# A change to a kernel

A Trainium2 kernel in Tile. Each change is traced through the code before it is run; then its result is given, and at the end why.

## The inputs

From the reference program:

~~~python
D_MODEL = 1024
BATCH = 1
SEQ = 256
DEPTH = 1
ML_HEADS = 4
ML_DQK = 128
ML_DV = 256
CONV_K = 4
RET_HEADS = 4
RET_DQK = 128
RET_DV = 256
ROPE_BASE = 10000.0
CHUNK = 128
N_EXPERTS = 32
TOP_K = 4
D_EXPERT = D_MODEL
SWIGLU_LIMIT = 7.0
SWIGLU_ALPHA = 1.702
EXPERT_BLOCK = 256
EPS = 1e-5
ML_QK_W = ML_HEADS * ML_DQK
ML_V_W = ML_HEADS * ML_DV
RET_QK_W = RET_HEADS * RET_DQK
RET_V_W = RET_HEADS * RET_DV
IN_SIZES = (2 * ML_QK_W, ML_V_W, ML_V_W, 2 * ML_HEADS, RET_QK_W, RET_QK_W, RET_V_W, RET_V_W, D_MODEL, D_MODEL)
D_IN = sum(IN_SIZES)
kernel_name = "hybrid_mlstm_retention_moe_adaln"
_drawn_inputs = setup_inputs
def setup_inputs(seed: int = 0) -> dict:
    key = jax.random.key(seed)
    ks = jax.random.split(key, 24)
    D, L, E, F = D_MODEL, DEPTH, N_EXPERTS, D_EXPERT
    nrm = lambda k, shape, s: jax.random.normal(k, shape, jnp.float32) * s
    x = nrm(ks[0], (BATCH, SEQ, D), 1.0)
    c = nrm(ks[1], (BATCH, D), 1.0)
    offsets = jax.random.randint(ks[2], (BATCH, 1), 0, 1024, dtype=jnp.int32)
    positions = offsets + jnp.arange(SEQ, dtype=jnp.int32)[None, :]
    b_i = -1.0 + nrm(ks[8], (L, ML_HEADS), 0.1)
    b_f = jnp.linspace(3.0, 6.0, ML_HEADS, dtype=jnp.float32)[None, :] + nrm(ks[9], (L, ML_HEADS), 0.1)
    return {
        "x": x,
        "c": c,
        "positions": positions,
        "w_ada": nrm(ks[3], (L, D, 6 * D), 0.5 * D ** -0.5),
        "b_ada": nrm(ks[4], (L, 6 * D), 0.02),
        "norm_mix_g": 1.0 + nrm(ks[5], (L, D), 0.02),
        "w_in": nrm(ks[6], (L, D, D_IN), D ** -0.5),
        "conv_w": nrm(ks[7], (L, CONV_K, 2 * ML_QK_W), CONV_K ** -0.5),
        "conv_b": nrm(ks[10], (L, 2 * ML_QK_W), 0.02),
        "b_if": jnp.concatenate([b_i, b_f], axis=-1),
        "ml_norm_g": 1.0 + nrm(ks[11], (L, ML_V_W), 0.02),
        "ret_norm_g": 1.0 + nrm(ks[12], (L, RET_V_W), 0.02),
        "w_branch_ml": nrm(ks[13], (L, ML_V_W, D), ML_V_W ** -0.5),
        "w_branch_ret": nrm(ks[14], (L, RET_V_W, D), RET_V_W ** -0.5),
        "w_out": nrm(ks[15], (L, D, D), D ** -0.5),
        "norm_ffn_g": 1.0 + nrm(ks[16], (L, D), 0.02),
        "w_router": nrm(ks[17], (L, D, E), D ** -0.5),
        "b_router": nrm(ks[18], (L, E), 0.01),
        "w_gate_up": nrm(ks[19], (L, E, D, 2 * F), D ** -0.5),
        "b_gate_up": nrm(ks[20], (L, E, 2 * F), 0.02),
        "w_down": nrm(ks[21], (L, E, F, D), F ** -0.5),
        "b_down": nrm(ks[22], (L, E, D), 0.02),
        "norm_final_g": 1.0 + nrm(ks[23], (D,), 0.02),
    }
def setup_inputs(seed=0):
    import zlib
    import numpy as np
    out = dict(_drawn_inputs(seed))
    spreads = {}
    factors = {'norm_mix_g': 7.214,
     'conv_b': 64.0,
     'ml_norm_g': 64.0,
     'ret_norm_g': 8.0,
     'norm_ffn_g': 13.699,
     'b_router': 28.898,
     'b_gate_up': 31.96,
     'b_down': 64.0,
     'norm_final_g': 8.572,
     'conv_w': 4.174}
    for name, (base, spread) in spreads.items():
        noise = np.random.default_rng([zlib.crc32(name.encode()), seed]).standard_normal(out[name].shape)
        drawn = base * np.exp(spread * noise) if base else spread * noise
        out[name] = __import__('jax').numpy.asarray(drawn.astype(out[name].dtype))
    for name, factor in factors.items():
        out[name] = (out[name] * factor).astype(out[name].dtype)
    return out
~~~

## The kernel

This version passes the check below. Parts that the changes do not touch are left out, as marked.

~~~python
import math
from contextlib import ExitStack
import numpy as np
import concourse.bass as bass
import concourse.tile as tile
from concourse import mybir
from concourse.bass import ds
from concourse._compat import with_exitstack
F32 = mybir.dt.float32
F32R = mybir.dt.float32r
BF16 = mybir.dt.bfloat16
I32 = mybir.dt.int32
U32 = mybir.dt.uint32
AF = mybir.ActivationFunctionType
OP = mybir.AluOpType
AX = mybir.AxisListType
PSUM = bass.MemoryType.PSUM
D = 1024
T = 256
# ... lines 20 to 22 left out
E = 32
K = 4
CAP = 64
EPS = 1e-5
QS = DK ** -0.5
BIG = 3.0e38
ALPHA = 1.702
LIMIT = 7.0
TAIL = ((0, 256), (256, 384), (384, 512))
def const_a(c):
    p = np.arange(128)
    ident = np.eye(128, dtype=np.float32)
# ... lines 35 to 41 stand in the diff
    rel = s[None, :] - s[:, None]
    causal = np.where(rel >= 0, 0.0, -1e30)
    decay = np.where(rel[:, None, :] >= 0, np.exp(lg[None, :, None] * np.maximum(rel, 0.0)[:, None, :]), 0.0) * QS
    kdec = np.exp(lg[None, :] * (127.0 - s)[:, None]) * QS
    qdec = np.broadcast_to(np.exp(lg[:, None] * (s + 1.0)[None, :])[None], (128, H, 128))
    inv = np.broadcast_to(10000.0 ** (-np.arange(64) / 64.0), (128, 64))
    parts = [causal, decay.reshape(128, -1), kdec, qdec.reshape(128, -1), inv]
    return np.ascontiguousarray(np.concatenate(parts, axis=1).astype(np.float32))
def rsqrt(nc, dst, v, t):
# ... lines 51 to 54 left out
    nc.vector.tensor_scalar(t, t, -0.5, 1.5, op0=OP.mult, op1=OP.add)
    nc.vector.tensor_mul(dst, dst, t)
class Weight:
    def __init__(self, tiles, dim=1):
        self.tiles, self.dim = tiles, dim
    def __getitem__(self, at):
        at = list(at) + [slice(None)] * (3 - len(at))
        i = at[self.dim]
        size = (8, 512)[self.dim - 1] // 2
        n, off = divmod(i if isinstance(i, int) else i.start, size)
        at[self.dim] = off if isinstance(i, int) else slice(off, off + i.stop - i.start)
        assert isinstance(i, int) or off + i.stop - i.start <= size
        return self.tiles[n][tuple(at)]
class Pieces:
    def __init__(self, tiles, cuts):
        self.tiles, self.cuts = tiles, cuts
    def __getitem__(self, at):
        _, k, cs = at
        n, off = divmod(8 * cs.start, 2048)
        width = cs.stop - cs.start
        assert (cs.start, cs.stop) in self.cuts and off + 8 * width <= 2048
        off += k * width
        return self.tiles[n].rearrange("p a b -> p (a b)")[:, off:off + width]
@with_exitstack
def block(ctx, tc, I, out, dbg=None):
    nc = tc.nc
    pe, dve, act, pool, sp = nc.tensor, nc.vector, nc.scalar, nc.gpsimd, nc.sync
    dbg = dbg or (lambda name, ap: None)
    cst = ctx.enter_context(tc.tile_pool(name="cst", bufs=1))
    big = ctx.enter_context(tc.tile_pool(name="big", bufs=1))
    def sb(pool_, shape, name, dt=F32, tag=None, bufs=None):
        return pool_.tile(shape, dt, name=name, tag=tag or name, bufs=bufs)
    def f32v(ap):
        return ap.bitcast(F32)
# ... lines 89 to 95 left out
    def place(tags, name, dim=1, pool_=big, cuts=((0, 512),)):
# ... lines 97 to 101 left out
        tiles = [region(tag, half, name + h, pool_=pool_) for tag, h in zip(tags, "ab")]
        return Weight(tiles, dim) if len(cuts) == 1 else Pieces(tiles, cuts)
    def oldest():
        return sorted(ready, key=lambda t: (ready[t], t))[:2]
    def flat(t):
        return t.rearrange("p a b -> p (a b)")
    def wslot(src, name, dim=1):
        w = place(oldest(), name, dim)
        for i, t in enumerate(w.tiles):
# ... lines 111 to 120 stand in the diff
    posm = sb(cst, [128, 2, E], "posm")
    lg = sb(cst, [128, 2, E + 4], "lg")
    pool.memset(lg, BIG)
    negm = sb(cst, [128, 2], "negm")
    mask = sb(cst, [128, 2, E], "mask", BF16)
    wm = sb(cst, [128, 2, E], "wm")
    wmT = sb(cst, [E, T], "wmT")
    rc = sb(cst, [128, 2], "rc")
    cols = sb(cst, [128, 128], "cols")
    nb = sb(cst, [1, E + 1], "nb", I32)
    fsc = sb(cst, [128, 8], "fsc")
    fsh = sb(cst, [128, 8], "fsh")
    gf = sb(cst, [128, D], "gf")
    ss = sb(cst, [128, 6, 2], "ss")
    blocks_of = lambda name: (lambda *i: (lambda h: I[name][(*i, h)]))
    ada, win = blocks_of("ada"), blocks_of("win")
    BADA, GMIX, GFFN, CW, CB, GML, GRET, GFIN = 0, 48, 56, 64, 96, 104, 112, 120
    def row_of(col8, dst, name, psum):
        for hf in range(2):
            p = psum(f"{name}{hf}")
            for q in range(4):
                k = hf * 4 + q
                pe.transpose(p[:, q * 128:(q + 1) * 128], col8[:, k:k + 1].to_broadcast([128, 128]), ident)
            act.activation(dst[:, hf * 512:(hf + 1) * 512], p, AF.Copy)
    ps = ctx.enter_context(tc.tile_pool(name="ps", bufs=2, space=PSUM))
    mm, tr, at = (lambda name, tag=tag, bufs=bufs: ps.tile([128, 512], F32, name=name, tag=tag, bufs=bufs)
                  for tag, bufs in (("mm", 4), ("tr", 2), ("at", 2)))
    def row_sum(row, z):
# ... lines 149 to 161 stand in the diff
        wt = mctx.enter_context(tc.tile_pool(name="wt", bufs=4))
        y = region("U6a", [128, 2, D], "y")
        U6b = region("U6b", [128, 2048], "U6b")
        ring = [0]
        def t2(name):
            ring[0] += 1
            i = ring[0] % 3 * 512
            return U6b[:, i:i + 512]
        wada = {}
        def load_ada(j, tag, q):
            if j not in wada:
                wada[j] = place(["U2a", "U1b"] if j == 1 else [tag + "a", tag + "b"], f"wada{j}", 2)
            for i in range(2):
                cs = slice(i * 1024, (i + 1) * 1024)
                sp.dma_start(flat(wada[j].tiles[q])[:, cs], ada(j)(q)[:, cs])
        wfirst = [place([f"W{z}a", f"W{z}b"], f"wfirst{z}") for z in range(3)]
        def load_first(z, s):
            h, cs = s // 2, slice(s % 2 * 1024, (s % 2 + 1) * 1024)
            sp.dma_start(flat(wfirst[z].tiles[h])[:, cs], win(z)(h)[:, cs])
        sp.dma_start(ca, I["const_a"])
# ... lines 182 to 185 left out
        sp.dma_start(rv, I["rows"])
        for t in range(2):
            sp.dma_start(x[:, t], I["x"][0, t * 128:(t + 1) * 128])
# ... lines 189 to 201 left out
        for i, z in enumerate((3, 0, 1, 2)):
# ... lines 203 to 207 left out
        def ada_cols(j, part, rhs, c0=0, n=4):
            p2 = tr(f"adac{j}{c0}")
            for q in range(n):
                pe.matmul(p2[:, q:q + 1], part[:, q * 128:(q + 1) * 128], rhs, start=True, stop=True)
            i = 4 * j + c0
            dve.tensor_add(mod[:, i:i + n], p2[:, :n], cols[:, BADA + i:BADA + i + n])
        def ada_mm(j, tag, q):
            p = tr(f"ada{j}{q}")
# ... lines 216 to 220 left out
            part = t2(f"part{j}{q}")
            dve.tensor_copy(part[:, :128], p[:, :128])
            act.activation(part[:, 128:256], p[:, 128:256], AF.Copy)
            return lambda: ada_cols(j, part, quad, 2 * q, 2)
        def row_seed(dst, off):
            pool.memset(dst, 0.0)
            sp.dma_start(dst[0:1], I["b_ada"][:, off:off + D])
        def ada_dve(js):
            for j in js:
                w = wslot(ada(j), f"wada{j}")
                row = {4: gm, 5: gm, 10: gf, 11: gf}.get(j)
                if row is not None:
                    part = row[:, (j % 2) * 512:(j % 2 + 1) * 512]
                else:
                    part = U6b[:, 1536:2048]
                for k in range(8):
                    if k or row is not None:
                        dve.scalar_tensor_tensor(part, w[:, k], csil[:, k:k + 1], part, op0=OP.mult, op1=OP.add)
# ... lines 239 to 276 left out
        def products1(o, k, part, a, i=0):
# ... lines 278 to 283 left out
        def products(o, w, name, a, row=None, cs=slice(0, 512)):
            n = cs.stop - cs.start
            per = 512 // n
            for q in range(0, 8, per):
# ... lines 288 to 290 left out
                part = split(wq, f"{name}q{q}")
# ... lines 292 to 298 left out
        def productsT(o, k, part):
            wh, wl = part
            for b in range(4):
                dst = o[b // 2][:, (b % 2) * 256:(b % 2 + 1) * 256]
                cs = slice(b * 128, (b + 1) * 128)
# ... lines 304 to 318 left out
        def modulated(k):
            hf = hfs[k % 3]
# ... lines 321 to 342 left out
        held = {}
# ... lines 344 to 358 left out
        def conv(z):
            cv = {}
            def taps(b):
                o = oqk[z]
                src = o[b // 2][:, (b % 2) * 256:(b % 2 + 1) * 256]
                return z * 4 + b, src, lambda j: cols[:, CW + j * 8 + z * 4 + b:CW + j * 8 + z * 4 + b + 1]
            for b in range(6):
                if b < 4:
                    c8, src, tap = taps(b)
# ... lines 368 to 371 left out
                if 0 < b < 5:
                    c8, src, tap = taps(b - 1)
# ... lines 374 to 377 left out
        def gate_weights():
            step = lambda part, q: wifs[:, part, q * 32:q * 32 + 288].rearrange("p (k c) -> p k c", c=36)[:, :, 0:4]
# ... lines 380 to 413 left out
        def gates():
# ... lines 415 to 435 left out
            for c in range(2):
                cs = slice(c * 128, (c + 1) * 128)
# ... lines 438 to 459 left out
        def weights_of_scores():
# ... lines 461 to 483 left out
            for c in range(2):
                cs = slice(c * 128, (c + 1) * 128)
# ... lines 486 to 526 left out
        def projections():
            names = ("v1", "rqk0", "rqk1", "rv0")
            parts = {}
# ... lines 530 to 543 left out
        with tc.manual_schedule(engines=engines):
# ... lines 545 to 593 left out
            for s in range(4):
# ... lines 595 to 609 left out
                else:
                    p2.append(split(wv0[:, ks[1]:ks[1] + 1], f"v0q{ks[1]}"))
# ... lines 612 to 621 left out
        with tc.manual_schedule(engines={pe.engine}):
            held["wv1"] = wslot(win(3), "v1")
            sp.dma_start(cb, I["const_b"])
            for z in range(2):
                held[f"wrqk{z}"] = wslot(win(6 + z), f"rqk{z}")
            held["wrv0"] = wslot(win(8), "rv0")
# ... lines 628 to 645 left out
        gm = sb(m, [128, D], "gm")
        row_seed(gm, 2 * D)
        def layernorm(src, name, den):
            st = sb(m, [128, 8, 6], f"st{name}", tag="st")
            mv = sb(m, [128, 8, 2], f"mv{name}", tag="mv")
            for c in range(2):
                for h in range(H):
                    dve.bn_stats(st[:, c * 4 + h], src[:, c, h, :DV])
                    dve.bn_aggr(mv[:, c * 4 + h], st[:, c * 4 + h])
            sc = sb(m, [128, 8], f"sc{name}", tag="lnsc")
            if den is not None:
# ... lines 657 to 659 left out
                dve.tensor_scalar(sc, r2, EPS, None, op0=OP.add)
            else:
                dve.tensor_scalar(sc, mv[:, :, 1], EPS, None, op0=OP.add)
# ... lines 663 to 667 left out
            for c in range(2):
                for h in range(H):
                    i = c * 4 + h
                    dve.tensor_scalar(src[:, c, h, :DV], src[:, c, h, :DV], mv[:, i, 0:1], sc[:, i:i + 1],
# ... lines 672 to 676 left out
        dv = nS[:, :, :, DV]
        dve.tensor_scalar(den, dv, -1.0, None, op0=OP.mult)
        dve.tensor_tensor(den, den, dv, op=OP.max)
        dve.tensor_tensor(den, den, gc[:, :, 64:68], op=OP.max)
        den = den.rearrange("p c h -> p (c h)")
        dve.reciprocal(den, den)
        layernorm(nS, "m", den)
        brow = sb(m2, [128, E], "brow")
# ... lines 685 to 691 stand in the diff
                act.activation(rvv[:, t, z * 512:(z + 1) * 512], o[t], AF.Copy)
            some(5)
        rqT, rkT = (U3a[:, z * 1024:(z + 1) * 1024].rearrange("p (t h j) -> p t h j", t=2, h=H) for z in range(2))
        rqd, rkd = qi, kw
        for t in range(2):
            for z, dst in ((0, rqT), (1, rkT)):
                p = tr(f"rT{z}{t}")
                for h in range(H):
                    pe.transpose(p[:, h * 128:(h + 1) * 128], rqk[z][:, t, h], ident)
                act.activation(dst[:, t].rearrange("p h j -> p (h j)"), p, AF.Copy)
        dve.tensor_mul(rqd.rearrange("p h j -> p (h j)"), rqT[:, 1].rearrange("p h j -> p (h j)"), qdec)
        dve.tensor_tensor(rkd, rk[:, 0], kdec.rearrange("p (h o) -> p h o", o=1).to_broadcast([128, H, 128]), op=OP.mult)
        for c in range(2):
            p = at(f"RS{c}")
# ... lines 706 to 709 left out
        for hp in range(2):
            p = at(f"Rs{hp}")
# ... lines 712 to 714 left out
            act.activation(Rs[:, 2 * hp:2 * hp + 2].rearrange("p h d -> p (h d)"), p, AF.Copy)
        rS = U4a[:, 0:2048].rearrange("p (c h d) -> p c h d", c=2, h=H)
        for c in range(2):
            for hp in range(2):
                p = at(f"rnum{c}{hp}")
# ... lines 720 to 725 left out
                act.activation(rS[:, c, 2 * hp:2 * hp + 2].rearrange("p h d -> p (h d)"), p, AF.Copy)
# ... lines 727 to 729 left out
        def gated(src, off, func, name):
            for z in range(2):
                o = proj1(win(off + z), f"{name}{z}", hh)
                for t in range(2):
                    s = t2(f"sg{name}{z}{t}")
                    act.activation(s, o[t], func)
                    for q in range(2):
                        d = src[:, t, 2 * z + q, :DV]
                        dve.tensor_mul(d, d, s[:, q * DV:(q + 1) * DV])
                some(6)
        def transposed(yHL, src, gcol, name, ks=range(4)):
            yH, yL = yHL
            for k2 in ks:
                p = tr(f"yT{name}{k2}")
                for q in range(2):
                    for t in range(2):
                        pe.transpose(p[:, q * 256 + t * 128:q * 256 + (t + 1) * 128], src(t, k2 * 2 + q), ident)
                if gcol is None:
                    pv = p.rearrange("p (q j) -> p q j", q=2)
                    act.activation(yH[:, 2 * k2:2 * k2 + 2], pv, AF.Copy)
                    dve.tensor_sub(yL[:, 2 * k2:2 * k2 + 2], pv, f32v(yH[:, 2 * k2:2 * k2 + 2]))
                else:
                    for q in range(2):
                        k = k2 * 2 + q
                        pq = p[:, q * 256:(q + 1) * 256]
                        g = cols[:, gcol + k:gcol + k + 1]
                        act.activation(yH[:, k], pq, AF.Copy, scale=g)
# ... lines 757 to 765 left out
        yy = [region("U3" + h, [128, 8, T], "ym" + h, F32R) for h in "ab"]
# ... lines 767 to 784 left out
        for z in range(2):
            row_sum(gm, z)
        dve.scalar_tensor_tensor(fsc, mod[:, 32:40], 1.0, cols[:, GFFN:GFFN + 8], op0=OP.add, op1=OP.mult)
        dve.tensor_copy(fsh, mod[:, 24:32])
        bp = at("rbias")
        for k in range(8):
            pe.matmul(bp[:, :E], fsh[:, k:k + 1].to_broadcast([128, 128]), wr[:, k], start=k == 0, stop=k == 7)
        dve.tensor_add(brow, bp[:, :E], brow)
        wrs = wr
        dve.tensor_tensor(wrs, wr, fsc.rearrange("p (k o) -> p k o", o=1).to_broadcast([128, 8, E]), op=OP.mult)
        yy = [region("U3" + h, [128, 8, T], "yr" + h, F32R) for h in "ab"]
        transposed(yy, heads(rS), GRET, "r")
        free("U4a")
        oo = [region("U5" + h, [128, 8, T], "o" + h, F32R) for h in "ab"]
        wb = blocks_of("bret")
        for z in range(2):
            zs = slice(z * 512, (z + 1) * 512)
            o = proj1(wb(z), f"bret{z}", yy)
            for t in range(2):
                tmp = t2(f"br{z}{t}")
                dve.tensor_mul(tmp, o[t], gr[:, t, zs])
                dve.tensor_add(y[:, t, zs], y[:, t, zs], tmp)
            transposed(oo, lambda t, k: y[:, t, k * 128:(k + 1) * 128], None, "o", range(2 * z, 2 * z + 2))
        dbg("y", y)
        free("U3a", "U3b", "U4b", "U6a", "U6b")
# ... lines 810 to 817 stand in the diff
            for c0, c1 in ((0, 256), (256, 512)) if z else ((0, 512),):
                n = c1 - c0
                cs = slice(z * 512 + c0, z * 512 + c1)
                o = [mm(f"wout{z}_{c0}p{t}")[:, :n] for t in range(2)]
                products(o, w, f"wout{z}_{c0}", oo, row=gm[:, cs], cs=slice(c0, c1))
                k0, nk = (z * 512 + c0) // 128, n // 128
                if part == 2:
                    loads.enter_context(tc.manual_schedule(engines={sp.engine}))
                    chain.enter_context(tc.manual_schedule(engines={pe.engine}))
                for t in range(2):
                    dve.tensor_add(x[:, t, cs], x[:, t, cs], o[t])
                for t in range(2):
                    dve.scalar_tensor_tensor(o[t], x[:, t, cs], 1.0, x[:, t, cs], op0=OP.mult, op1=OP.mult,
                                             accum_out=ss[:, part, t:t + 1])
                for i in range(0, 2 * nk, 4):
                    tk = [(j // nk, k0 + j % nk) for j in range(i, i + 4)]
                    p = tr(f"x1T{part}{i}")
                    for j, (t, k) in enumerate(tk):
# ... lines 836 to 843 stand in the diff
                if part == 1:
# ... lines 845 to 851 stand in the diff
        dve.tensor_scalar(ss[:, 2], ss[:, 2], 1.0 / D, EPS, op0=OP.mult, op1=OP.add)
        rsqrt(nc, rc, ss[:, 2], ss[:, 3])
        for t in range(2):
            dve.scalar_tensor_tensor(lg[:, t, :E], lp[:, t * E:(t + 1) * E], rc[:, t:t + 1], brow, op0=OP.mult, op1=OP.add)
        dbg("lg", lg[:, :, :E])
        mx = sb(m2, [128, 2, 8], "mx")
        m4 = sb(m2, [128, 2, 8], "m4")
        pool.memset(m4, BIG)
        lr = sb(m2, [128, 2, E + 4], "lr")
# ... lines 861 to 866 left out
        pp = at("pos")
# ... lines 868 to 870 left out
        row_sum(gf, 0)
        dve.scalar_tensor_tensor(posm, pp[:, :2 * E].rearrange("p (t e) -> p t e", t=2), 1.0, mask, op0=OP.add, op1=OP.mult)
# ... lines 873 to 875 left out
    s = ctx.enter_context(tc.tile_pool(name="moe", bufs=2, reuse_waits="tile"))
    zctx = ExitStack()
    z = zctx.enter_context(tc.tile_pool(name="z", bufs=1, reuse_waits="tile"))
    yacc = None
    def weights():
        ws = sb(s, [128, 2], "ws", bufs=1)
        for t in range(2):
            act.activation(wm[:, t], lg[:, t, :E], AF.Exp, bias=negm[:, t:t + 1])
        dve.tensor_mul(wm, wm, mask)
        dve.tensor_reduce(ws, wm, axis=AX.X, op=OP.add)
        dve.reciprocal(ws, ws)
        dve.tensor_tensor(wm, wm, ws.rearrange("p (t o) -> p t o", o=1).to_broadcast([128, 2, E]), op=OP.mult)
        dbg("wm", wm)
    def blocks():
        p = at("cnt")
        pe.matmul(p[:, :E], tri[:, 1], mask[:, 0], start=True, stop=False)
        pe.matmul(p[:, :E], tri[:, 1], mask[:, 1], start=False, stop=True)
        nbf = sb(s, [1, 2, E], "nbf", bufs=1)
        dve.tensor_scalar(nbf[:, 0], p[0:1, :E], float(CAP), None, op0=OP.is_gt)
        for b in range(2, T // CAP):
            dve.tensor_scalar(nbf[:, 1], p[0:1, :E], float(b * CAP), None, op0=OP.is_gt)
            dve.tensor_add(nbf[:, 0], nbf[:, 0], nbf[:, 1])
        dve.tensor_copy(nb[:, :E], nbf[:, 0])
        dve.tensor_reduce(nbf[:, 1, 0:1], nbf[:, 0], axis=AX.X, op=OP.add)
        dve.tensor_copy(nb[:, E:E + 1], nbf[:, 1, 0:1])
        p = at("wmT")
        for t in range(2):
            pe.transpose(p[:E, t * 128:(t + 1) * 128], wm[:, t], ident)
        dve.tensor_copy(wmT, p[:E, :T])
    def gather(pair):
        oh = s.tile([128, 2, 2, CAP], F32, name=f"oh{pair}", tag="oh")
        for t in range(2):
            for q in range(2):
                e = 2 * pair + q
                dve.tensor_scalar(oh[:, t, q], iota, posm[:, t, e:e + 1], rc[:, t:t + 1], op0=OP.is_equal, op1=OP.mult)
        xg = s.tile([128, 8, 128], F32, name=f"xg{pair}", tag="xg")
        def step(hf):
            p = tr(f"xgp{pair}{hf}")
            for q in range(2):
                k = hf * 2 + q
                for t in range(2):
                    pe.matmul(p[:, q * 128:(q + 1) * 128], x[:, t, k * 128:(k + 1) * 128],
                              oh[:, t].rearrange("p q s -> p (q s)"), start=t == 0, stop=t == 1)
            for q in range(2):
                k = hf * 2 + q
                pq = p[:, q * 128:(q + 1) * 128]
                if q:
                    dve.tensor_scalar(xg[:, k], pq, fsc[:, k:k + 1], fsh[:, k:k + 1], op0=OP.mult, op1=OP.add)
                else:
                    act.activation(xg[:, k], pq, AF.Identity, bias=fsh[:, k:k + 1], scale=fsc[:, k:k + 1])
        return xg, step
    def combiner(pair):
        ow = tmp.tile([128, 2, 2, CAP], F32, name=f"ow{pair}", tag="ow", bufs=1)
        for t in range(2):
# ... lines 930 to 941 stand in the diff
        sg = tmp.tile([128, 256], F32, name=f"sg{name}", tag="sws")
        dve.tensor_scalar(g[:r], v[:, 0], LIMIT, None, op0=OP.min)
        act.activation(sg[:r], g[:r], AF.Sigmoid, scale=ALPHA)
        dve.tensor_scalar(a[:r], v[:, 1], LIMIT, -LIMIT, op0=OP.min, op1=OP.max)
        dve.scalar_tensor_tensor(a[:r], a[:r], 1.0, g[:r], op0=OP.add, op1=OP.mult)
        dve.tensor_mul(a[:r], a[:r], sg[:r])
    o, todo = [], []
    def finish(base, c0, c1, src):
        if c0 == 0:
            o[:] = [s.tile([128, D], F32, name=f"o{t}", tag="xg") for t in range(2)]
        cs = slice(c0, c1)
        i = FIN.index(c0)
        for t in range(2):
            dve.tensor_add(x2[:, t, cs], base[:, t, cs], src[t])
        for t in range(2):
            dve.scalar_tensor_tensor(o[t][:, cs], x2[:, t, cs], 1.0, x2[:, t, cs], op0=OP.mult, op1=OP.mult,
                                     accum_out=ss[:, i, t:t + 1])
        if c1 < D:
            for t in range(2):
                dve.tensor_mul(o[t][:, cs], x2[:, t, cs], gn[:, cs])
# ... lines 962 to 967 left out
        dve.tensor_scalar(ss[:, 2], ss[:, 2], 1.0 / D, EPS, op0=OP.mult, op1=OP.add)
        rsqrt(nc, ss[:, 5], ss[:, 2], ss[:, 4])
        for t in range(2):
            r = ss[:, 5, t:t + 1]
            act.activation(o[t][:, :512], o[t][:, :512], AF.Copy, scale=r)
            dve.tensor_scalar(o[t][:, 512:c0], o[t][:, 512:c0], r, None, op0=OP.mult)
            dve.scalar_tensor_tensor(o[t][:, c0:], x2[:, t, c0:], r, gn[:, c0:], op0=OP.mult, op1=OP.mult)
            for n in range(2):
                ns = slice(n * 512, (n + 1) * 512)
                sp.dma_start(out[0, t * 128:(t + 1) * 128, ns], o[t][:, ns])
    FIN = (0, 512, 768, 896)
    NP = E // 2
    def gu(pair, n, q):
        return wslot(w1(2 * pair + q, n), f"gu{pair}{n}{q}")
    def dn(pair, n, q):
        return wslot(w2(2 * pair + q, n), f"dn{pair}{n}{q}")
    early = {(0, n, q): gu(0, n, q) for n, q in ((1, 0), (1, 1), (0, 1), (2, 0), (2, 1), (3, 0), (3, 1))}
    early[0, 0, 0] = place(["Za", "Zb"], "gu000", pool_=z)
# ... lines 986 to 1044 stand in the diff
                cuts = ((0, 512),)
# ... lines 1046 to 1057 stand in the diff
                for k in range(8):
# ... lines 1059 to 1077 stand in the diff
            x2 = region(tags[0], [128, 2, D], "x2")
# ... lines 1079 to 1088 stand in the diff
        zero = s.tile([128, 128], F32, name="zero", tag="oh")
# ... lines 1090 to 1103 stand in the diff
                oh = s.tile([128, 2, CAP], F32, name="ohx", tag="oh")
                ow = tmp.tile([128, 2, CAP], F32, name="owx", tag="ow", bufs=1)
# ... lines 1106 to 1112 stand in the diff
                act.activation(cwT, p[:CAP, :T], AF.Copy)
                xg = s.tile([128, 8, CAP], F32, name="xgx", tag="xg")
                p = tr("xgpx")
                for k in range(8):
                    for t in range(2):
                        pe.matmul(p[:, k * CAP:(k + 1) * CAP], x[:, t, k * 128:(k + 1) * 128], oh[:, t],
                                  start=t == 0, stop=t == 1)
                for k in range(8):
                    act.activation(xg[:, k], p[:, k * CAP:(k + 1) * CAP], AF.Identity,
                                   bias=fsh[:, k:k + 1], scale=fsc[:, k:k + 1])
                aT = tmp.tile([128, 8, CAP], F32, name="aTx", tag="aT", bufs=1)
# ... lines 1124 to 1130 stand in the diff
                    swiglu(p, a, f"x{n}", CAP)
                    p = tr(f"aTpx{n}")
# ... lines 1133 to 1148 stand in the diff
            finish(x2, c0, c1, [yacc[t][c0 // 512][:, a:a + c1 - c0] for t in range(2)])
_INS = ["x", "positions", "b_ada", "b_if", "b_router", "b_down"]
_ROWS = ["b_ada", "norm_mix_g", "norm_ffn_g", "conv_w", "conv_b", "ml_norm_g", "ret_norm_g", "norm_final_g"]
def halves(w, dim=1, rows="kp"):
    *lead, _, cols = w.shape
    w = w.reshape(*lead, *((8, 128) if rows == "kp" else (128, 8)), cols // 512, 512)
    n = len(lead)
    k, p, b, c = (n, n + 1, n + 2, n + 3) if rows == "kp" else (n + 1, n, n + 2, n + 3)
    w = w.transpose(*range(n), b, p, k, c)
    if dim == 1:
        w = w.reshape(*lead, cols // 512, 128, 2, 2048).swapaxes(-2, -3)
    else:
        w = w.reshape(*lead, cols // 512, 128, 8, 2, 256).transpose(*range(n + 1), n + 3, n + 1, n + 2, n + 4)
    return np.ascontiguousarray(w.reshape(*lead, cols // 512, 2, 128, 2048))
def apart(a):
    return a.reshape(*a.shape[:-1], -1, 256, 2).swapaxes(-1, -2).reshape(a.shape)
def arranged(inputs):
    I = {n: np.asarray(a) for n, a in inputs.items()}
    arrays = {n: np.ascontiguousarray(I[n]) for n in _INS}
    arrays["const_a"] = const_a(I["c"])
    arrays["const_b"] = const_b()
    arrays["rows"] = np.concatenate([I[n].reshape(-1, 128) for n in _ROWS])
    win = I["w_in"][0]
    arrays["win"] = halves(np.concatenate([win[:, :3072], win[:, 3080:]], axis=1))
    by_rows = lambda w: np.ascontiguousarray(w.reshape(8, 128, -1).swapaxes(0, 1).reshape(128, -1))
    arrays["wif"] = by_rows(win[:, 3072:3080])
    arrays["wr"] = by_rows(I["w_router"][0])
    ada = I["w_ada"][0]
    arrays["ada"] = np.concatenate([halves(ada[:, :2048], 2, "pk"), halves(ada[:, 2048:], 1, "pk")])
    for n, name in (("bml", "w_branch_ml"), ("bret", "w_branch_ret")):
        arrays[n] = halves(I[name][0])
    wout = I["w_out"][0]
    arrays["wout"] = np.concatenate([halves(wout[:, :512]), halves(wout[:, 512:], 2)])
    arrays["bgu"] = np.ascontiguousarray(apart(I["b_gate_up"][0]).reshape(E, 4, 512).swapaxes(0, 1).reshape(128, 512))
    arrays["w1"] = halves(apart(I["w_gate_up"][0]))
    w2 = I["w_down"][0]
    arrays["w2"] = halves(w2)
    last = w2[E - 2:, :, 512:].reshape(2, 8, 128, 512).swapaxes(1, 2)
    tail = [last[:, :, :, c0:c1].reshape(2, 128, -1) for c0, c1 in TAIL]
    tail = np.concatenate(tail, axis=2).reshape(2, 128, 2, 2048).swapaxes(1, 2)
    arrays["tail"] = np.ascontiguousarray(tail)
    return arrays
# ... lines 1191 to 1197 stand in the diff
    for n, a in arrays.items():
        feed[f"in_{n}"] = a
        I[n] = nc.dram_tensor(f"in_{n}", a.shape, mybir.dt.from_np(a.dtype), kind="ExternalInput").ap()
    o = nc.dram_tensor("out_0", (1, T, D), F32, kind="ExternalOutput").ap()
    with tile.TileContext(nc) as tc:
        block(tc, I, o)
    r = run_bass_kernel_spmd(nc, [feed], core_ids=[0])
    return r.results[0]["out_0"]
~~~

## The check

Each version is built for the chip and then run in the instruction-level simulator with its race detector on. The run must end, and the outputs must be finite and agree with the reference within bounds. A version can fail by a data race, a semaphore race, a deadlock, NaN or inf, wrong values, a read of memory that it has not written, or a refusal by the build. The simulator fills memory that was never written with NaN and refuses most reads of bytes that still belong to an earlier tile. Tile gives a tile its slot at its first write; tiles of one tag take their slots in the order in which the code first writes them, while other ready work may be reordered; a deadlock over slots is found when the kernel is built. The race detector takes semaphore waits and drains, with what follows from them, as order. Queue order serves between TensorE's matmuls and transposes, except in the row-tile case below; on another engine it does not order a compute instruction's write after an earlier compute instruction's read, whatever the distance. It also counts as data races, when nothing orders them, two engines on one PSUM bank and 32-partition quadrant, reads included; two matmuls from different row tiles of one tiling mode into one bank and quadrant; and two Pool instructions in which different Q7 cores both read or both write the same 16 partitions, the cores being counted from each operand's start partition. A wait on an engine's compute instruction covers its earlier compute instructions. Most reads of SBUF or PSUM bytes last written under another tensor's name are refused, padding included.

## Change 1, to the kernel above

~~~diff
--- before.py
+++ after.py
@@ -35,7 +35,8 @@
     iota = np.broadcast_to(np.arange(1, 65, dtype=np.float32), (128, 64))
     before = (p[:, None] < p[None, :]).astype(np.float32)
     quad = ((p % 32) == 0).astype(np.float32)[:, None]
-    return np.ascontiguousarray(np.concatenate([ident, iota, before, quad, c[0].reshape(128, 8)], axis=1))
+    thirds = ((p[:, None] % 32 == np.arange(32)[None]) & (p[:, None] < 96)).astype(np.float32)
+    return np.ascontiguousarray(np.concatenate([ident, iota, before, quad, c[0].reshape(128, 8), thirds], axis=1))
 def const_b():
     s = np.arange(128, dtype=np.float64)
     lg = np.log((1.0 - 2.0 ** (-5.0 - np.arange(H, dtype=np.float32))).astype(np.float64))
@@ -111,10 +112,11 @@
             sp.dma_start(flat(t), src(i))
         return w
     LO, HI = slice(0, 4), slice(4, 8)
-    ca = sb(cst, [128, 329], "ca")
+    ca = sb(cst, [128, 361], "ca")
     ident, iota, quad = ca[:, 0:128], ca[:, 128:192], ca[:, 320:321]
     x = sb(cst, [128, 2, D], "x")
-    bgu = sb(cst, [128, 512], "bgu")
+    bgu = sb(cst, [96, 4, 512], "bgu", BF16)
+    id3 = sb(cst, [96, E], "id3", BF16)
     ones = sb(cst, [128, 128], "ones")
     dve.memset(ones, 1.0)
     tri = sb(cst, [128, 2, 128], "tri", BF16)
@@ -149,13 +151,8 @@
         p = tr(f"rs{z}")
         pe.matmul(p, ones, row[:, z * 512:(z + 1) * 512], start=True, stop=True)
         act.activation(row[:, z * 512:(z + 1) * 512], p, AF.Copy)
-    def selector(pair):
-        sel = cst.tile([128, 4, 2, CAP], F32, name=f"sel{pair}", tag="sel")
-        dve.tensor_copy(sel, ident.rearrange("p (n e o) -> p n e o", n=4, o=1)[:, :, 2 * pair:2 * pair + 2].to_broadcast([128, 4, 2, CAP]))
-        return sel
-    def bias(p, sel, n):
-        pe.matmul(p, sel[:, n].rearrange("p q s -> p (q s)"), bgu, start=True, stop=False, skip_group_check=True)
-        return p
+    def bias(p, e, n, rows=slice(0, CAP)):
+        pe.matmul(p[rows], id3[:, e:e + 1].to_broadcast([96, CAP]), bgu[:, n], start=True, stop=False, skip_group_check=True)
     with ExitStack() as mctx:
         m2 = mctx.enter_context(tc.tile_pool(name="rout", bufs=1))
         m = mctx.enter_context(tc.tile_pool(name="mix", bufs=1))
@@ -685,7 +682,16 @@
         sp.dma_start(brow, bass.AP(tensor=I["b_router"].tensor, offset=I["b_router"].offset, ap=[[0, 128], [1, E]]))
         wr = sb(m2, [128, 8, E], "wr")
         sp.dma_start(flat(wr), I["wr"])
-        sp.dma_start(bgu, I["bgu"])
+        bf = sb(m2, [128, 512], "bf")
+        bp3 = sb(m2, [128, 3, 512], "bp3", BF16)
+        sp.dma_start(bf, I["bgu"])
+        for i in range(3):
+            act.activation(bp3[:, i], bf, AF.Copy)
+            if i < 2:
+                dve.tensor_sub(bf, bf, bp3[:, i])
+            for n in range(4):
+                sp.dma_start(bgu[i * 32:(i + 1) * 32, n], bp3[n * 32:(n + 1) * 32, i])
+        dve.tensor_copy(id3, ca[:96, 329:361])
         for z in range(2):
             o = proj1(win(8 + z), f"rv{z}", hh) if z else held["rv0"]
             for t in range(2):
@@ -810,8 +816,6 @@
         wb = blocks_of("wout")
         lp = at("logits")
         loads, chain = ExitStack(), ExitStack()
-        pending = {}
-        sel = selector(0)
         part = 0
         for z in range(2):
             w = wslot(wb(z), f"wout{z}", dim=1 + z)
@@ -836,8 +840,6 @@
                         pe.transpose(p[:, j * 128:(j + 1) * 128], x[:, t, k * 128:(k + 1) * 128], ident)
                     xt = sb(m2, [128, 4, 128], f"xt{part}{i}", tag="x1T", bufs=2)
                     act.activation(xt.rearrange("p k j -> p (k j)"), p, AF.Copy)
-                    if part == 2:
-                        pending[0, 0] = bias(mm("gup00"), sel, 0)
                     for j, (t, k) in enumerate(tk):
                         pe.matmul(lp[:, t * E:(t + 1) * E], xt[:, j], wrs[:, k],
                                   start=k == 0 and t == 0, stop=k == 7, skip_group_check=True)
@@ -845,7 +847,6 @@
                     act.activation(warm, ss[:, 0, 0:1], AF.Sqrt)
                     dve.tensor_add(ss[:, 0], ss[:, 0], ss[:, 1])
                 part += 1
-        pending[0, 1] = bias(mm("gup01"), sel, 1)
         dbg("x1", x)
         free("U5a", "U5b")
         dve.tensor_add(ss[:, 2], ss[:, 0], ss[:, 2])
@@ -930,12 +931,15 @@
             for q in range(2):
                 e = 2 * pair + q
                 dve.tensor_scalar(ow[:, t, q], iota, posm[:, t, e:e + 1], wm[:, t, e:e + 1], op0=OP.is_equal, op1=OP.mult)
-        cwT = tmp.tile([128, T], F32, name=f"cwT{pair}", tag="cwT", bufs=1)
-        p = tr(f"cwp{pair}")
-        for t in range(2):
-            pe.transpose(p[:, t * 128:(t + 1) * 128], ow[:, t].rearrange("p q s -> p (q s)"), ident)
-        act.activation(cwT, p[:, :T], AF.Copy)
-        return cwT
+        ohT = tmp.tile([128, T], F32R, name=f"ohT{pair}", tag="ohT", bufs=1)
+        wsl = tmp.tile([128, 1], F32, name=f"wsl{pair}", tag="wsl", bufs=2)
+        def turn():
+            p = tr(f"cwp{pair}")
+            for t in range(2):
+                pe.transpose(p[:, t * 128:(t + 1) * 128], ow[:, t].rearrange("p q s -> p (q s)"), ident)
+            dve.tensor_scalar(ohT, p[:, :T], 0.0, None, op0=OP.is_gt)
+            dve.tensor_reduce(wsl, p[:, :T], axis=AX.X, op=OP.add)
+        return ohT, wsl, turn
     def swiglu(p, a, name, r=128):
         v = p[:r].rearrange("p (z f) -> p z f", z=2)
         g = tmp.tile([128, 256], F32, name=f"g{name}", tag="swg")
@@ -986,59 +990,69 @@
     first = {(0, 0, 0): dn(0, 0, 0), (0, 0, 1): dn(0, 0, 1)}
     for i, tz in enumerate(early[0, 0, 0].tiles):
         sp.dma_start(flat(tz), w1(0, 0)(i))
+    yacc = [[mm(f"ya{t}{n}") for n in range(2)] for t in range(2)]
+    waiting = []
+    def fill():
+        while waiting:
+            waiting.pop(0)()
+    xg, step = gather(0)
+    for hf in range(2):
+        step(hf)
+    weights()
     for pair in range(NP):
         last = pair == NP - 1
-        if pair:
-            sel = selector(pair)
-        xg, step = gather(pair)
-        for hf in range(2 if pair == 0 else 4):
-            step(hf)
-        if pair == 0:
-            weights()
         def activated(n, p):
             a = tmp.tile([128, 256], F32, name=f"a{pair}{n}", tag="swa")
             swiglu(p, a, f"{pair}{n}")
-            p = tr(f"aTp{pair}{n}")
-            for q in range(2):
-                pe.transpose(p[:, q * 128:(q + 1) * 128], a[:, q * 128:(q + 1) * 128], ident)
-            act.activation(aT[:, 2 * n:2 * n + 2].rearrange("p k s -> p (k s)"), p[:, :256], AF.Copy)
+            def turn(aT):
+                p = tr(f"aTp{pair}{n}")
+                for q in range(2):
+                    pe.transpose(p[:, q * 128:(q + 1) * 128], a[:, q * 128:(q + 1) * 128], ident)
+                act.activation(aT[:, 2 * n:2 * n + 2].rearrange("p k s -> p (k s)"), p[:, :256], AF.Copy)
+            waiting.append(lambda: turn(aT))
         order = (0, 1, 2, 3) if pair else (1, 0, 2, 3)
-        before = []
+        held = []
         for i, n in enumerate(order):
             w = [early.pop((pair, n, q), None) or gu(pair, n, q) for q in range(2)]
-            p = pending.pop((pair, n), None) or bias(at(f"gup{pair}{n}"), sel, n)
+            p = at(f"gup{pair}{n}")
+            for q in range(2):
+                bias(p, 2 * pair + q, n, slice(q * CAP, (q + 1) * CAP))
             for k in range(8):
                 for q in range(2):
                     pe.matmul(p[q * CAP:(q + 1) * CAP], xg[:, k, q * CAP:(q + 1) * CAP], w[q][:, k],
                               start=False, stop=k == 7, skip_group_check=True)
                 if pair == i == 0 and k in (1, 3):
                     step(2 + k // 2)
-            if pair == 0 and n == 3:
-                chain.close()
-            if pair == n == 0:
+                if k == 4:
+                    fill()
+                    if pair == 0 and i == 2:
+                        row_sum(gf, 1)
+            if pair == 0 and i == 1:
                 zctx.close()
                 tmp = ctx.enter_context(tc.tile_pool(name="tmp", bufs=2, reuse_waits="tile"))
             if i == (pair == 0):
                 aT = tmp.tile([128, 8, 128], F32, name=f"aT{pair}", tag="aT", bufs=1)
-            if i > (pair == 0):
-                while before:
-                    activated(*before.pop(0))
-            before.append((n, p))
-        activated(*before.pop())
-        if pair == 0:
-            row_sum(gf, 1)
-            yacc = [[mm(f"ya{t}{n}") for n in range(2)] for t in range(2)]
+                ohT, wsl, turn = combiner(pair)
+                waiting.append(turn)
+                if last:
+                    for t in range(2):
+                        dve.tensor_add(x2[:, t, 512:], x[:, t, 512:], yacc[t][1])
+            held.append((n, p))
+            if i >= (pair == 0):
+                while held:
+                    activated(*held.pop(0))
         if pair == 1:
             blocks()
-            bdk = tmp.tile([E, D], F32, name="bdk", tag="yp", bufs=1)
-            sp.dma_start(bdk, I["b_down"][0])
-            dve.tensor_mul(bdk, bdk, gf[:E])
-            for t in range(2):
-                for n in range(2):
-                    pe.matmul(yacc[t][n], wmT[:, t * 128:(t + 1) * 128], bdk[:, n * 512:(n + 1) * 512], start=False,
-                              stop=False, skip_group_check=True)
-        cwT = combiner(pair)
-        yp = tmp.tile([128, D], F32, name=f"yp{pair}", tag="yp", bufs=1)
+            for n in range(2):
+                bdk = tmp.tile([E, 512], F32, name=f"bdk{n}", tag="yp", bufs=1)
+                sp.dma_start(bdk, I["b_down"][0, :, n * 512:(n + 1) * 512])
+                dve.tensor_mul(bdk, bdk, gf[:E, n * 512:(n + 1) * 512])
+                def down_biases(n, bdk):
+                    for t in range(2):
+                        pe.matmul(yacc[t][n], wmT[:, t * 128:(t + 1) * 128], bdk, start=False, stop=False, skip_group_check=True)
+                waiting.append(lambda n=n, bdk=bdk: down_biases(n, bdk))
+        if not last:
+            xg, step = gather(pair + 1)
         for n in range(2):
             if not last:
                 w = [first.pop((pair, n, q), None) or dn(pair, n, q) for q in range(2)]
@@ -1046,12 +1060,12 @@
             else:
                 cuts = TAIL if n else ((0, 512),)
                 w = [place(oldest(), f"dn{pair}{n}{q}", cuts=cuts) for q in range(2)]
-                step = 512 if n else 1024
-                for i in range(0, 4096, step):
+                size = 512 if n else 1024
+                for i in range(0, 4096, size):
                     for q in range(2):
                         h, c = divmod(i, 2048)
                         src = I["tail"][q, h] if n else w2(2 * pair + q, n)(h)
-                        sp.dma_start(flat(w[q].tiles[h])[:, c:c + step], src[:, c:c + step])
+                        sp.dma_start(flat(w[q].tiles[h])[:, c:c + size], src[:, c:c + size])
             for c0, c1 in cuts:
                 p = at(f"dnp{pair}{n}{c0}")
                 cs = slice(n * 512 + c0, n * 512 + c1)
@@ -1059,19 +1073,31 @@
                     for q in range(2):
                         pe.matmul(p[q * CAP:(q + 1) * CAP, :c1 - c0], aT[:, k, q * CAP:(q + 1) * CAP], w[q][:, k, c0:c1],
                                   start=k == 0, stop=k == 7, skip_group_check=True)
-                dve.tensor_mul(yp[:, cs], p[:, :c1 - c0], gf[:, cs])
+                    if k == 3:
+                        fill()
+                    if n and k > 3 and not last:
+                        step(k - 4)
+                yp = tmp.tile([128, 512], F32, name=f"yp{pair}{n}{c0}", tag="yp", bufs=1)[:, :c1 - c0]
+                dve.scalar_tensor_tensor(yp, p[:, :c1 - c0], wsl, gf[:, cs], op0=OP.mult, op1=OP.mult)
                 if todo:
                     finish(*todo.pop())
                 if last and n:
                     y2 = tr(f"y2{c0}").rearrange("p (t c) -> p t c", t=2)
                     for t in range(2):
-                        pe.matmul(y2[:, t, :c1 - c0], cwT[:, t * 128:(t + 1) * 128], yp[:, cs], start=True, stop=True)
+                        pe.matmul(y2[:, t, :c1 - c0], f32v(ohT[:, t * 128:(t + 1) * 128]), yp, start=True, stop=True)
                     todo.append((x2, 512 + c0, 512 + c1, [y2[:, t, :c1 - c0] for t in range(2)]))
                     continue
-                for t in range(2):
-                    pe.matmul(yacc[t][n], cwT[:, t * 128:(t + 1) * 128], yp[:, cs], start=pair == 0, stop=pair >= NP - 2,
-                              skip_group_check=True)
+                parts = [tmp.tile([128, 512], F32R, name=f"yp{h}{pair}{n}", tag=f"yp{h}", bufs=1) for h in "hl"]
+                act.activation(parts[0], yp, AF.Copy)
+                dve.tensor_sub(parts[1], yp, f32v(parts[0]))
+                def combine(pair, n, ohT, parts):
+                    for t in range(2):
+                        for i, part in enumerate(parts):
+                            pe.matmul(yacc[t][n], ohT[:, t * 128:(t + 1) * 128], part, start=pair == i == 0,
+                                      stop=i == 1 and pair >= NP - 2, skip_group_check=True)
+                waiting.append(lambda pair=pair, n=n, ohT=ohT, parts=parts: combine(pair, n, ohT, parts))
                 if last:
+                    fill()
                     todo.append((x, 0, 512, [yacc[t][0] for t in range(2)]))
         if pair == NP - 2:
             tags = oldest()
@@ -1079,10 +1105,9 @@
             gn = region(tags[1], [128, D], "gn")
             for tag in tags:
                 del ready[tag]
-            row_of(cols[:, GFIN:GFIN + 8], gn, "gn", tr)
-            for t in range(2):
-                dve.tensor_add(x2[:, t, 512:], x[:, t, 512:], yacc[t][1])
+            waiting.append(lambda: row_of(cols[:, GFIN:GFIN + 8], gn, "gn", tr))
     finish(*todo.pop())
+    chain.close()
     loads.close()
     more = nc.values_load(nb[0:1, E:E + 1], min_val=0, max_val=T * K // CAP)
     with tc.If(more > 0):
@@ -1090,14 +1115,14 @@
         dve.memset(zero, 0.0)
         for t in range(2):
             for n in range(2):
-                pe.matmul(yacc[t][n], zero, bgu, start=True, stop=True)
+                pe.matmul(yacc[t][n], zero, gf[:, :512], start=True, stop=True)
         with tc.For_i(0, E, 1) as e:
             pcur = s.tile([128, 2], F32, name="pcur", tag="pcur", bufs=1)
             wcur = s.tile([128, 2], F32, name="wcur", tag="wcur", bufs=1)
-            sel = cst.tile([128, 4, CAP], F32, name="selx", tag="sel")
+            sel = s.tile([96, CAP], BF16, name="selx", tag="selx", bufs=1)
             dve.tensor_copy(pcur, posm[:, :, ds(e, 1)].rearrange("p t o -> p (t o)"))
             dve.tensor_copy(wcur, wm[:, :, ds(e, 1)].rearrange("p t o -> p (t o)"))
-            dve.tensor_copy(sel, ident.rearrange("p (n e) -> p n e", n=4)[:, :, ds(e, 1)].to_broadcast([128, 4, CAP]))
+            dve.tensor_copy(sel, id3[:, ds(e, 1)].to_broadcast([96, CAP]))
             n_e = nc.values_load(nb[0:1, ds(e, 1)], min_val=0, max_val=T // CAP - 1)
             with tc.For_i(0, n_e, 1) as b:
                 dve.tensor_scalar(pcur, pcur, float(-CAP), None, op0=OP.add)
@@ -1106,7 +1131,7 @@
                 for t in range(2):
                     dve.tensor_scalar(oh[:, t], iota, pcur[:, t:t + 1], rc[:, t:t + 1], op0=OP.is_equal, op1=OP.mult)
                     dve.tensor_scalar(ow[:, t], iota, pcur[:, t:t + 1], wcur[:, t:t + 1], op0=OP.is_equal, op1=OP.mult)
-                cwT = tmp.tile([CAP, T], F32, name="cwTx", tag="cwT", bufs=1)
+                cwT = tmp.tile([CAP, T], F32, name="cwTx", tag="swa")
                 p = tr("cwpx")
                 for t in range(2):
                     pe.transpose(p[:CAP, t * 128:(t + 1) * 128], ow[:, t], ident)
@@ -1124,7 +1149,7 @@
                 for n in range(4):
                     w = wslot(lambda h: I["w1"][ds(e, 1), n, h].rearrange("o p c -> (o p) c"), f"gux{n}")
                     p = at(f"gupx{n}")
-                    pe.matmul(p[:CAP], sel[:, n], bgu, start=True, stop=False)
+                    pe.matmul(p[:CAP], sel, bgu[:, n], start=True, stop=False)
                     for k in range(8):
                         pe.matmul(p[:CAP], xg[:, k], w[:, k], start=False, stop=k == 7)
                     a = tmp.tile([128, 256], F32, name=f"ax{n}", tag="swa")
@@ -1133,16 +1158,16 @@
                     for q in range(2):
                         pe.transpose(p[:, q * CAP:(q + 1) * CAP], a[:CAP, q * 128:(q + 1) * 128], ident[:CAP, :CAP])
                     act.activation(aT[:, 2 * n:2 * n + 2].rearrange("p k s -> p (k s)"), p[:, :2 * CAP], AF.Copy)
-                yp = tmp.tile([CAP, D], F32, name="ypx", tag="yp", bufs=1)
                 for n in range(2):
                     ns = slice(n * 512, (n + 1) * 512)
                     w = wslot(lambda h: I["w2"][ds(e, 1), n, h].rearrange("o p c -> (o p) c"), f"dnx{n}")
                     p = at(f"dnpx{n}")
                     for k in range(8):
                         pe.matmul(p[:CAP], aT[:, k], w[:, k], start=k == 0, stop=k == 7)
-                    dve.tensor_mul(yp[:, ns], p[:CAP], gf[:CAP, ns])
+                    yp = tmp.tile([CAP, 512], F32, name=f"ypx{n}", tag="yp", bufs=1)
+                    dve.tensor_mul(yp, p[:CAP], gf[:CAP, ns])
                     for t in range(2):
-                        pe.matmul(yacc[t][n], cwT[:, t * 128:(t + 1) * 128], yp[:, ns], start=False, stop=True,
+                        pe.matmul(yacc[t][n], cwT[:, t * 128:(t + 1) * 128], yp, start=False, stop=True,
                                   skip_group_check=True)
         for c0, c1 in zip(FIN, FIN[1:] + (D,)):
             a = c0 % 512
@@ -1191,7 +1216,7 @@
 def kernel(**inputs):
     import concourse.bacc as bacc
     from concourse.bass_utils import run_bass_kernel_spmd
-    nc = bacc.Bacc("TRN2", target_bir_lowering=False, num_devices=1)
+    nc = bacc.Bacc("TRN2", target_bir_lowering=False, num_devices=1, dynamic_dma_scratch_size=1024)
     arrays = arranged(inputs)
     I = {}
     feed = {}
~~~

### Trace

1. The diff, hunk by hunk.
 - `const_a`: appends `thirds`, 32 columns.
 - `ca` grows from 329 to 361; `bgu` becomes [96, 4, 512] BF16; new `id3` [96, 32] BF16.
 - `selector` is removed; `bias` writes `p[rows]` with K = 96.
 - `bf` and `bp3` in pool `rout`: a three-way BF16 split, then 12 SBUF-to-SBUF DMAs.
 - `pending` and `sel` are removed around w_out.
 - `combiner` gives `ohT` (F32R), `wsl` and a deferred `turn`.
 - Main loop: `yacc` is taken first; a `waiting` list is drained by `fill()`; `bdk` becomes two tiles under tag `yp`, bufs=1.
 - Down projection: `yp` is [128, 512], `yph`/`ypl` are new, `combine` is deferred.
 - `row_of(gn)` is deferred; `chain.close()` moves behind the last `finish`.
 - Overflow loop: `selx`, `cwTx` under tag `swa`, `ypx` per half.
 - `dynamic_dma_scratch_size=1024`.

2. Constants. Widths are 128 + 64 + 128 + 1 + 8 = 329, and `thirds` fills 329:361, which `dve.tensor_copy(id3, ca[:96, 329:361])` reads. `thirds[p, e]` is 1 where p % 32 == e and p < 96. `arranged` puts expert e, block n in row n*32+e. The DMA `bgu[i * 32:(i + 1) * 32, n] <- bp3[n * 32:(n + 1) * 32, i]` puts part i in row i*32+e. Contracting over 96 rows adds the three parts of expert e. The 12 DMAs cover i = 0..2, n = 0..3, so all of `bgu` is written. The residual subtraction precedes the next rounding. The values hold.

3. Does the second `start=True` clear the first half's sums? `bias` runs for q = 0 on rows 0:64 and q = 1 on rows 64:128 of one bank. The Trainium skill (PSUM) bounds the cleared zone to the bank times the quadrants written: quadrants 0-1, then 2-3. They are disjoint, and both precede the k loop. Closed.

4. Deferred `turn(aT)`. For pair 1, i = 0 allocates `aT` before `activated`; n = 0, 1, 2 are drained at k == 4 of i = 1, 2, 3, and n = 3 at k == 3 of down n = 0, before k = 6 reads `aT[:, 6]`. The lambda reads `aT` at the call, while it is still this pair's tile. For pair 0, i = 1 allocates it and i = 2 drains n = 1 and n = 0. Closed.

5. Accumulation in `yacc`. `combine(0, 0)` runs at k == 3 of down n = 1 and `combine(0, 1)` at k == 4 of pair 1, i = 0; each carries start for its first part. The down biases come later with start=False. At pair 15, `combine(14, 1)` is drained at i = 0, k == 4, before `dve.tensor_add(x2[:, t, 512:], ...)`. Order is right.

6. Single-slot `ohT`, `yph`, `ypl`. The readers `combine(p, 1)` run in pair p+1 at i = 0, k == 4. The next `ohT` is written at i = 1, k == 4, and the next parts in the down section. PE issues the readers first, so the slots free up. Closed.

7. Single-slot `yp` with `bdk`, at pair 1. The code is
 `bdk = tmp.tile([E, 512], F32, name=f"bdk{n}", tag="yp", bufs=1)`
 `sp.dma_start(bdk, I["b_down"][0, :, n * 512:(n + 1) * 512])`
 `waiting.append(lambda n=n, bdk=bdk: down_biases(n, bdk))`.
 Trip n = 0: `bdk0` takes the slot once pair 0's `yp` has been split into its parts; nothing blocks that. Its PE reader is only appended. Trip n = 1: `bdk1` wants the same slot, so its DMA must wait for the release of `bdk0`, which depends on all accessors, `down_biases(0, bdk0)` included. Is that reader reachable without anything behind `bdk1`'s DMA?

8. Where is it issued? After i = 3 and `blocks()`, `waiting` is [turn of n = 3, down_biases 0, down_biases 1]. `gather(2)` drains nothing. The next `fill()` is at k == 3 in down n = 0 of pair 1, behind the matmuls of k = 0..3 for q = 0, 1. Those read `w = [first.pop((pair, n, q), None) or dn(pair, n, q) ...]`. `first` holds only (0, 0, 0) and (0, 0, 1), so pair 1 calls `dn(1, 0, 0)` and `dn(1, 0, 1)` here, and `wslot` issues their `sp.dma_start` now, in code after `bdk1`'s DMA.

9. Can SP or PE go round? At part == 2, reached with z = 1 and c0 = 256, the kernel does `loads.enter_context(tc.manual_schedule(engines={sp.engine}))` and `chain.enter_context(tc.manual_schedule(engines={pe.engine}))`. Before the change `chain` closed at pair 0, n == 3. Now both close after the final `finish`, so at pair 1 both engines are held to the written order, taking the name `manual_schedule` at its word. SP: bdk0, bdk1, dn(1,0,0), dn(1,0,1). PE: down matmuls k = 0..3, turn, down_biases(0), down_biases(1). The cycle is: bdk1's DMA waits for bdk0's slot; the slot waits for down_biases(0); that stands on PE behind the down matmuls; those wait for dn(1,0,*); those DMAs stand on SP behind bdk1's. Nothing in it depends on timing or data. The old code issued the bias matmuls in line with one [E, D] `bdk`, so no second tile waited there.

10. Could another slot or engine break it? `yp` has bufs=1 and both `bdk` tiles carry that tag; tiles of one tag get slots in first-write order. The weights sit in `big` regions, but their loads share the SP queue. The only escape would be SP order not being binding under `manual_schedule`, whose definition is not printed.

11. Remaining places. In the overflow loop `cwTx` holds one of two `swa` slots while `ax0`..`ax3` pass through the other; slots come from a free pool, so ax1 can take ax0's slot. Space: `tmp` grows about 2 KiB, `rout` by 5 KiB, `cst` about nothing since `sel` goes; the scratch setting appears to return 15 KiB. Printed DMAs are on SP, and by the Trainium skill (DMA) HWDGE keeps no descriptor ring in SBUF, so the smaller scratch does not starve them.

12. Weighing. Arithmetic, PSUM groups and lifetimes hold elsewhere. The wait around `bdk1` is met on every schedule that keeps SP and PE in written order, and it appears while scheduling, before any simulation. The forecast is a deadlock over the `yp` slot, found by the build; the residual doubt is the meaning of `manual_schedule`.

Verdict before the run: it deadlocks (chance of passing: 17 in 100).

### Result

The version deadlocked.

~~~text
DeadlockException: Deadlock detected!
Tile oh4_4270 (needed by I-4271, InstTensorScalarPtr from kernel.py::911) is waiting for a slot of tag 'oh' of pool 'moe' (bufs=2); all of that tag's slots are held by oh2_3720, oh3_3997.
Tile bdk1_3717 (needed by I-3718, InstDMACopy from kernel.py::1048) is waiting for a slot of tag 'yp' of pool 'tmp' (bufs=1); all of that tag's slots are held by bdk0_3714.
Tile ow3_4133 (needed by I-4134, InstTensorScalarPtr from kernel.py::933) is waiting for a slot of tag 'ow' of pool 'tmp' (bufs=1); all of that tag's slots are held by ow2_3860.
If the tiles on a line above must be live at the same time, raise bufs= for their tag or give some of them another tag.
  line 1227, in kernel: with tile.TileContext(nc) as tc:
~~~

## Trying a fix

Steps 7 to 9 found this fault: bdk1_3717 waits for the single slot of tag 'yp' in pool 'tmp', held by bdk0_3714. The waits for oh4_4270 and ow3_4133 follow from the stopped PE. The repair supplies bdk1 with a slot already free: pair 0's 'yph'.

~~~diff
--- before.py
+++ after.py
@@ -1045,5 +1045,5 @@
             blocks()
             for n in range(2):
-                bdk = tmp.tile([E, 512], F32, name=f"bdk{n}", tag="yp", bufs=1)
+                bdk = tmp.tile([E, 512], F32, name=f"bdk{n}", tag=("yp", "yph")[n], bufs=1)
                 sp.dma_start(bdk, I["b_down"][0, :, n * 512:(n + 1) * 512])
                 dve.tensor_mul(bdk, bdk, gf[:E, n * 512:(n + 1) * 512])
~~~

The last readers of yph01, in combine(0, 1), are issued at k == 4 of pair 1's first block, before bdk1 is loaded. Both bias readers come at k == 3 of the down loop, before yp10 and yph10 are written, so neither write waits for later work. A slot still has 2 KiB per partition, so no space is added. The risk is a second fault hidden so far, in the overflow loop, the space or the numerics. Chance of passing: 77 in 100.

The patched version passed the check.

The pass confirms that separate slots end the circle; it does not test other tags or placements. The patched version was not run on a chip. For the check, the patch cures the fault and keeps the deferred bias matmuls; `bdk1` only waits for `yph01`'s readers. A `fill()` between the trips might be another place to mend; it was not run. The forecast's "yp10" is `yp100`, from `name=f"yp{pair}{n}{c0}"`.

## Why change 1 failed

The deciding rule is Tile's release rule: a slot is held until every accessor of its tile is done, readers not yet issued included. The message shows only that the slot was still held. Before the change one `[E, D]` tile `bdk` served both halves, its matmuls were issued in line, and `chain` closed in pair 0, so no second `bdk` waited.

On a chip. The build stops while the instructions are being ordered, so no program exists and nothing reaches a chip.

The trace in hindsight. The forecast was right, and steps 7 to 9 decided it.

Two small slips. Step 10 names SP order as the only escape, but PE order not being binding would be another, since `down_biases(0)` could then go ahead of the down matmuls. Step 9's "final `finish`" is `finish(*todo.pop())` before the overflow test; a later `finish(x2, c0, c1, ...)` stands after it.

Steps 9 and 10 read `manual_schedule` by its name; the message confirms the slot pair, not that definition. Step 11's scratch figure, 15 KiB, rests on the unit of the setting, which is not printed. The patched version's pass settles the doubts about space, `cwTx` under `swa`, and the bias groups for this check.

To carry over. When a change defers a tile's readers into a queue drained later, check whether more tiles of the same tag are first written before the drain than the tag has slots, and whether the drain, or work ahead of it, needs anything that stands behind the waiting write on an engine kept in written order.
